# A change to a kernel

A Trainium2 kernel in Tile. Each change is traced through the code before it is run; then its result is given, and at the end why.

## The inputs

From the reference program:

~~~python
D_MODEL = 1024
BATCH = 1
SEQ = 2048
DEPTH = 1
GRID_W = 64
CTX_LEN = 256
D_MIX = D_MODEL
RET_DIM = 64
RET_WIDTH = D_MIX // 2
RET_HEADS = RET_WIDTH // RET_DIM
RWKV_DIM = 64
RWKV_WIDTH = D_MIX - RET_WIDTH
RWKV_HEADS = RWKV_WIDTH // RWKV_DIM
DECAY_LORA = 64
ICLR_LORA = 64
GATE_LORA = 128
CHUNK = 128
CONV_W = 3
N_EXPERTS = 16
EC_CAPACITY = 2
D_EXPERT = D_MODEL
ROPE_BASE = 10000.0
NORM_EPS = 1e-6
RWKV_GN_EPS = 64e-5
RET_COLS = 5 * RET_WIDTH
RWKV_SPLITS = (RWKV_WIDTH, RWKV_WIDTH, RWKV_WIDTH, DECAY_LORA, DECAY_LORA, ICLR_LORA, GATE_LORA, GATE_LORA)
RWKV_COLS = sum(RWKV_SPLITS)
D_IN = RET_COLS + RWKV_COLS
kernel_name = 'hybrid_retention_rwkv7_ecmoe_dit_layer'
_drawn_inputs = setup_inputs
def setup_inputs(seed: int = 0) -> dict:
    key = jax.random.key(seed)
    ks = jax.random.split(key, 24)
    nrm = lambda k, shape, s: s * jax.random.normal(k, shape, jnp.float32)
    L, D, W, E, F = DEPTH, D_MODEL, RWKV_WIDTH, N_EXPERTS, D_EXPERT
    return {
        'x': nrm(ks[0], (BATCH, SEQ, D), 1.0),
        'c': nrm(ks[1], (BATCH, D), 1.0),
        'ctx': nrm(ks[2], (BATCH, CTX_LEN, D), 1.0),
        'c_ctx': nrm(ks[3], (D,), 1.0),
        'w_mod': nrm(ks[4], (L, D, 6 * D), 0.5 * D ** -0.5),
        'b_mod': nrm(ks[5], (L, 6 * D), 0.02),
        'norm_gains': 1.0 + nrm(ks[6], (L, 4, D), 0.1),
        'w_in': nrm(ks[7], (L, D, D_IN), D ** -0.5),
        'rwkv_conv': jnp.array([0.3, 1.0, 0.3], jnp.float32)[None, :, None] + nrm(ks[8], (L, CONV_W, RWKV_COLS), 0.05),
        'rwkv_w0': jnp.linspace(-6.0, -1.0, W, dtype=jnp.float32) + nrm(ks[9], (L, 2, W), 0.1),
        'rwkv_w2': nrm(ks[10], (L, 2, DECAY_LORA, W), 0.5 * DECAY_LORA ** -0.5),
        'rwkv_a0': nrm(ks[11], (L, W), 0.1),
        'rwkv_a2': nrm(ks[12], (L, ICLR_LORA, W), 0.5 * ICLR_LORA ** -0.5),
        'rwkv_g2': nrm(ks[13], (L, 2, GATE_LORA, W), GATE_LORA ** -0.5),
        'rwkv_k_k': 0.85 + nrm(ks[14], (L, W), 0.05),
        'rwkv_k_a': 1.0 + nrm(ks[15], (L, W), 0.05),
        'rwkv_r_k': nrm(ks[16], (L, W), 0.1),
        'rwkv_lnx_w': 1.0 + nrm(ks[17], (L, W), 0.1),
        'rwkv_lnx_b': nrm(ks[18], (L, W), 0.02),
        'w_out': nrm(ks[19], (L, D_MIX, D), D_MIX ** -0.5),
        'w_router': nrm(ks[20], (L, D, E), D ** -0.5),
        'w_gate': nrm(ks[21], (L, E, D, F), D ** -0.5),
        'w_up': nrm(ks[22], (L, E, D, F), D ** -0.5),
        'w_down': nrm(ks[23], (L, E, F, D), F ** -0.5),
    }
def setup_inputs(seed=0):
    import zlib
    import numpy as np
    out = dict(_drawn_inputs(seed))
    spreads = {}
    factors = {'rwkv_lnx_b': 6.423}
    for name, (base, spread) in spreads.items():
        noise = np.random.default_rng([zlib.crc32(name.encode()), seed]).standard_normal(out[name].shape)
        drawn = base * np.exp(spread * noise) if base else spread * noise
        out[name] = __import__('jax').numpy.asarray(drawn.astype(out[name].dtype))
    for name, factor in factors.items():
        out[name] = (out[name] * factor).astype(out[name].dtype)
    return out
~~~

## The kernel

This version passes the check below. Parts that the changes do not touch are left out, as marked.

~~~python
from contextlib import ExitStack
import numpy as np
import concourse.bass as bass
import concourse.tile as tile
from concourse import mybir
from concourse._compat import with_exitstack
F32 = mybir.dt.float32
F32R = mybir.dt.float32r
BF16 = mybir.dt.bfloat16
I32 = mybir.dt.int32
AF = mybir.ActivationFunctionType
OP = mybir.AluOpType
AX = mybir.AxisListType
PSUM = bass.MemoryType.PSUM
D = 1024
T = 2048
TC = 256
HD = 64
W = 512
KT = 8
# ... lines 21 to 27 left out
def constants():
# ... lines 29 to 47 left out
    half = np.stack([(p % 32) < 16, (p % 32) >= 16], 1).astype(f)
# ... lines 49 to 61 left out
    same = p[:, None] // 8 == p[None, :] // 8
# ... lines 63 to 69 left out
def body(ctx: ExitStack, tc, a, out, scratch, stop=None, only=None):
    nc = tc.nc
    g = K()
    consts = ctx.enter_context(tc.tile_pool(name="consts", bufs=1))
    ident = consts.tile([128, 128], F32, name="ident")
# ... lines 75 to 89 left out
    g.r, g.nkk, g.b, g.km = (scratch(n, [4, 128, NTOK]) for n in ("s_r", "s_nkk", "s_b", "s_km"))
    g.sf, g.sb = (scratch(n, [4, 128, NTOK]) for n in ("s_sf", "s_sb"))
# ... lines 92 to 96 left out
    g.rb = scratch("s_rb", [T // 128, 128, 256])
# ... lines 98 to 104 left out
    def columns_phase():
        with ExitStack() as es:
# ... lines 107 to 109 left out
            u.wp = es.enter_context(tc.tile_pool(name="uw", bufs=2))
            u.pps = pps = es.enter_context(tc.tile_pool(name="up", bufs=1, space=PSUM))
# ... lines 112 to 124 left out
            for j in range(2):
                wm.append(pool.tile([128, KT, 256], F32, name="wm", bufs=2))
# ... lines 127 to 133 left out
            cv = a["rwkv_conv"].rearrange("l t n -> (l t) n")
# ... lines 135 to 154 left out
            def turned(tiles, n, k):
                pt = pps.tile([128, 512], F32, name="ht", bufs=2)
# ... lines 157 to 160 left out
                h = one.tile([128, 512], F32, name="hh", bufs=2)
# ... lines 162 to 178 left out
            def tiles_of(s, t0, m):
                src = ctx_d if s else x_d
                return [normed(src, 128, [(0, src[t0 + j:t0 + j + 128, :])]) for j in range(0, m, 128)]
            def new():
                return (big.tile([128, KT, WIDTH], F32R, name="hi"), big.tile([128, KT, WIDTH], F32R, name="lo"))
# ... lines 184 to 194 left out
            def store(s, t0, m, c, hi, lo):
# ... lines 196 to 210 left out
            pt = pps.tile([128, 512], F32, name="pz", bufs=2)
# ... lines 212 to 225 left out
            pt = pps.tile([128, 512], F32, name="pz", bufs=2)
            for j in range(8):
                if j >= 2:
                    wm.append(pool.tile([128, KT, 256], F32, name="wm", bufs=2))
# ... lines 230 to 238 left out
            pr = pps.tile([128, 512], F32, name="pz", bufs=2)
# ... lines 240 to 259 left out
            u.tp = es.enter_context(tc.tile_pool(name="ut", bufs=1))
# ... lines 261 to 264 left out
            for i, segs in enumerate(PARTS):
# ... lines 266 to 271 left out
                nxt = []
# ... lines 273 to 277 left out
    def mod_rows(u, pieces):
        for j in pieces:
            cols = slice(2048 + 256 * j, 2048 + 256 * j + 256)
            acc = u.tp.tile([128, 256], F32, name="macc")
            for k in range(KT):
# ... lines 283 to 288 left out
                else:
                    nc.vector.scalar_tensor_tensor(acc, w, u.csk[:, k, 0:1], acc, op0=OP.mult, op1=OP.add)
# ... lines 291 to 298 left out
    def u_cols(u, hi, lo, pieces, between):
        wp, tp, pps, lnb = u.wp, u.tp, u.pps, u.lnb
# ... lines 301 to 304 left out
        def weights(*cols):
            h = wp.tile([128, KT, 256], F32R, name="whi")
            l = wp.tile([128, KT, 256], F32R, name="wlo")
            n = sum(m for _, m in cols)
            for k in range(0, KT, 2):
# ... lines 310 to 314 left out
                nc.scalar.copy(out=h[:, k:k + 2, :n], in_=raw[:, :, :n])
                nc.vector.tensor_sub(l[:, k:k + 2, :n], raw[:, :, :n], h[:, k:k + 2, :n].bitcast(F32))
            return h, l
        def col_of(s, t0):
            return T + t0 if s else t0
        base_p = tp
        def conv(w, wc, m, pi, prow, dst):
            h, l = w
            s, t0, n, c0 = pieces[pi]
            for o in range(0, n, 256):
                ps = pps.tile([128, 258], F32, name="pu", bufs=3)
                cs_ = slice(c0 + o, c0 + o + 258)
                for k in range(KT):
                    for j, (x, y) in enumerate(((h, hi), (l, hi), (h, lo))):
# ... lines 329 to 331 left out
                d = dst[:m, o:o + 256]
# ... lines 333 to 335 left out
                nc.vector.scalar_tensor_tensor(t2[:m], ps[:m, 0:256], w_[0], t1[:m], op0=OP.mult, op1=OP.add)
                nc.vector.scalar_tensor_tensor(d, ps[:m, 2:258], w_[2], t2[:m], op0=OP.mult, op1=OP.add)
        iclr = tp.tile([128, 4, 768], F32, name="iclr")
        sub = ExitStack()
        tp = sub.enter_context(tc.tile_pool(name="ul", bufs=1, reuse_waits="tile"))
        lw = tp.tile([128, 2, W], F32, name="lw")
# ... lines 342 to 344 left out
        g2 = tp.tile([128, 2, W], F32, name="g2")
        nc.sync.dma_start(out=g2, in_=a["rwkv_g2"].rearrange("l t r n -> r (l t) n"))
        wt = weights((RET + 1536, 128), (RET + 1664, 64))
        for pi, (s, t0, n, _) in enumerate(pieces):
# ... lines 349 to 353 left out
            for hp in range(4):
                cs_ = slice(128 * hp, 128 * hp + 128)
                for d, dst in enumerate((g.sf, g.sb)):
                    ps = pps.tile([128, 512], F32, name="pz", bufs=2)
                    nc.tensor.matmul(ps[:, :n], lw[64 * d:64 * d + 64, 0, cs_], tw[64 * d:64 * d + 64, :n],
                                     start=True, stop=True)
                    sg = tp.tile([128, 512], F32, name="sg", bufs=3)
                    nc.scalar.activation(sg[:, :n], ps[:, :n], AF.Sigmoid,
                                         bias=prm[:, P_W0 + 4 * d + hp:P_W0 + 4 * d + hp + 1])
                    c = col_of(s, t0)
                    nc.scalar.dma_start(out=dst[hp, :, c:c + n], in_=sg[:, :n])
                ps = pps.tile([128, 512], F32, name="pz", bufs=2)
# ... lines 366 to 369 left out
        for pi, (s, t0, n, _) in enumerate(pieces):
            if s:
                continue
            for d in range(2):
                sg = tp.tile([128, 512], F32, name="sg", bufs=3)
                conv(wt, 128 * d, 128, pi, 14 + d, sg)
                nc.scalar.activation(sg[:, :n], sg[:, :n], AF.Sigmoid)
                for j in range(0, n, 128):
                    ps = pps.tile([128, 512], F32, name="pz", bufs=2)
                    nc.tensor.matmul(ps, sg[:, j:j + 128], g2[:, d, :], start=True, stop=True)
                    gt = tp.tile([128, 512], F32, name="gt", bufs=2)
                    nc.scalar.copy(out=gt, in_=ps)
                    nc.scalar.dma_start(out=g.g[d, t0 + j:t0 + j + 128, :], in_=gt)
        sub.close()
        sub = ExitStack()
        tp = sub.enter_context(tc.tile_pool(name="uk", bufs=1, reuse_waits="tile"))
# ... lines 386 to 388 left out
        for bi in range(0, 12, 2):
            if bi == 6:
                between()
            wt = weights(*[(RET + base[nm] + 128 * hp, 128) for nm, hp in blocks[bi:bi + 2]])
            for j in range(2):
                nm, hp = blocks[bi + j]
                if nm == "k":
                    kms[hp] = tp.tile([128, 768], F32, name="km")
                    rks[hp] = tp.tile([128, 768], F32, name="rk")
                for pi, (s, t0, n, _) in enumerate(pieces):
                    if nm == "r" and s:
                        continue
                    c = col_of(s, t0)
                    cv = tp.tile([128, 512], F32, name="cv", bufs=2)
                    conv(wt, 128 * j, 128, pi, base[nm] // 128 + hp, cv)
                    km = kms[hp][:, offs[pi]:offs[pi] + n]
                    if nm == "k":
                        k_piece(u, cv[:, :n], iclr[:, hp, offs[pi]:offs[pi] + n], km, hp, c, n, tp, pps)
                    elif nm == "r":
                        nc.sync.dma_start(out=g.r[hp, :, c:c + n], in_=cv[:, :n])
                        nc.vector.scalar_tensor_tensor(rks[hp][:, offs[pi]:offs[pi] + n], cv[:, :n],
                                                       prm[:, P_RK + hp:P_RK + hp + 1], km, op0=OP.mult, op1=OP.mult)
                    else:
                        hcols = slice(128 * hp, 128 * hp + 128)
                        major = lambda x: x.rearrange("(i p) c -> p i c", p=128)
                        ps = pps.tile([128, 4, 128], F32, name="pz", bufs=2)
                        for i in range(n // 128):
                            nc.tensor.matmul(ps[:, i, :], cv[:, 128 * i:128 * i + 128], centre, start=True, stop=True)
                        vt = tp.tile([128, 4, 128], F32, name="gt", bufs=2)
                        nc.scalar.copy(out=vt[:, :n // 128], in_=ps[:, :n // 128])
# ... lines 419 to 421 left out
                        ps = pps.tile([128, 512], F32, name="pz", bufs=2)
                        nc.tensor.matmul(ps[:, :n], blk, rks[hp][:, offs[pi]:offs[pi] + n], start=True, stop=True)
                        nc.vector.tensor_mul(cv[:, :n], ps[:, :n], cv[:, :n])
                        ps = pps.tile([128, 4, 128], F32, name="pz", bufs=2)
                        for i in range(n // 128):
                            nc.tensor.transpose(ps[:, i, :], cv[:, 128 * i:128 * i + 128], ident)
                        bt = tp.tile([128, 4, 128], F32, name="gt", bufs=2)
                        nc.vector.tensor_add(bt[:, :n // 128], ps[:, :n // 128],
                                             lnb[:, None, hcols].to_broadcast([128, n // 128, 128]))
                        nc.scalar.dma_start(out=major(g.bon[c:c + n, hcols]), in_=bt[:, :n // 128])
        sub.close()
    def k_piece(u, k, ic, km, hp, c, n, tp, pps):
        sq = tp.tile([128, 512], F32, name="sq", bufs=2)
        nc.scalar.activation(sq[:, :n], k, AF.Square, scale=prm[:, P_KK + hp:P_KK + hp + 1])
        ps = pps.tile([128, 512], F32, name="pz", bufs=2)
        nc.tensor.matmul(ps[:, :n], blk, sq[:, :n], start=True, stop=True)
        rn = tp.tile([128, 512], F32, name="rn", bufs=2)
        nc.scalar.activation(rn[:, :n], ps[:, :n], AF.Sqrt)
        nc.vector.tensor_scalar(rn[:, :n], rn[:, :n], 1e-12, None, op0=OP.max)
        nc.vector.reciprocal(rn[:, :n], rn[:, :n])
        nk = tp.tile([128, 512], F32, name="nk", bufs=2)
        nc.vector.scalar_tensor_tensor(nk[:, :n], k, u.nk_k[:, hp:hp + 1], rn[:, :n], op0=OP.mult, op1=OP.mult)
        nc.sync.dma_start(out=g.nkk[hp, :, c:c + n], in_=nk[:, :n])
        b = tp.tile([128, 512], F32, name="b", bufs=2)
        nc.vector.scalar_tensor_tensor(b[:, :n], nk[:, :n], -1.0, ic, op0=OP.mult, op1=OP.mult)
        nc.sync.dma_start(out=g.b[hp, :, c:c + n], in_=b[:, :n])
        t = tp.tile([128, 512], F32, name="sq", bufs=2)
        nc.vector.tensor_scalar(t[:, :n], ic, prm[:, P_KA + hp:P_KA + hp + 1], u.ka1[:, hp:hp + 1],
                                op0=OP.mult, op1=OP.add)
        nc.gpsimd.tensor_mul(km, t[:, :n], k)
        nc.sync.dma_start(out=g.km[hp, :, c:c + n], in_=km)
    if not only:
        columns_phase()
    if stop == "u":
        return
    C = 64
    NB = 256
    g.y = scratch("s_y", [2, T, W])
# ... lines 460 to 476 stand in the diff
            nc.gpsimd.memset(Dn, 0.0)
            nc.gpsimd.memset(Dt, 0.0)
            pc = pps.tile([128, 3, 2, 4, C], F32, name="pC", bufs=1)
            columns = ret_columns(es)
# ... lines 481 to 486 stand in the diff
            class Job:
# ... lines 488 to 549 stand in the diff
                    for q in range(2):
                        for b2 in range(2):
                            r0 = 64 * q + 32 * b2
                            src = ab[r0:r0 + 32, q].rearrange("p m h (y z t) -> p t y z (m h)", y=2, z=2)[:, :, b2]
                            nc.vector.transpose(out=xp[r0:r0 + 32].rearrange("p t j -> p (t j)"), in_=self.rev(src))
                    ma = one.tile([128, 16, 16], F32, name="ma")
                    rj = (lambda x: x[:, :, ::-1]) if d else (lambda x: x)
                    nc.vector.tensor_scalar(ma, rj(xp[:, :, 0:16]), half[:, 0:1], None, op0=OP.mult)
                    nc.vector.scalar_tensor_tensor(ma, rj(xp[:, :, 16:32]), half[:, 1:2], ma, op0=OP.mult, op1=OP.add)
# ... lines 559 to 565 stand in the diff
                                             dm[:, j:j + 1, 0:j + 1].to_broadcast(sh))
                        nc.gpsimd.tensor_add(dm[:, j + 1:16, 0:j + 1], dm[:, j + 1:16, 0:j + 1], tv)
# ... lines 568 to 691 stand in the diff
                    if i == 0:
                        t0, col = T, T
                        y0 = None
                    else:
# ... lines 696 to 717 stand in the diff
        pps = es.enter_context(tc.tile_pool(name="rps", bufs=1, space=PSUM))
        wv = w_in.rearrange("(k p) n -> p k n", p=128)
        rs = pool.tile([128, 20], F32, name="rs", bufs=1)
        nc.sync.dma_start(out=rs, in_=a["c_ret_small"])
        kdec = rs[:, 0:16].rearrange("p (d h) -> p d h", d=2)
        cdec = rs[:, 16:20, None].to_broadcast([128, 4, HD])
        H = [slice(0, 64), slice(64, 128)]
        hc = lambda h: slice(64 * h, 64 * h + 64)
        h8 = lambda x: x.rearrange("p (h e) -> p h e", e=HD)
        back = None
        def states(i, k, v, S):
            kx = pool.tile([128, W], F32, name="rt", bufs=1)
            for d, x in enumerate((kx, k)):
                nc.gpsimd.tensor_mul(h8(x), h8(k), kdec[:, d, :, None].to_broadcast([128, 8, HD]))
            yield
            ps = pps.tile([128, 2, 4, HD], F32, name="pr", bufs=1)
            for d in range(2):
                for h in range(8):
                    mm(ps[H[h % 2], d, h // 2, :], (kx, k)[d][:, hc(h)], v[:, hc(h)], start=True, stop=True)
            f = pool.tile([128, W], F32, name="ru")[:, 0:256]
            nc.scalar.copy(out=f.rearrange("p (s e) -> p s e", e=HD), in_=ps[:, 0])
            nc.sync.dma_start(out=g.kvf[i], in_=f)
            n = pool.tile([128, 4, HD], F32, name="rsb")
            if S is None:
                nc.vector.tensor_copy(n, ps[:, 1])
            else:
                nc.gpsimd.tensor_mul(n, S, cdec)
                nc.vector.tensor_add(n, n, ps[:, 1])
            if 1 <= i <= 16:
                nc.sync.dma_start(out=g.rb[i - 1], in_=n.rearrange("p s e -> p (s e)"))
            return n
        for j, kind in enumerate("qkvgg"):
            wh, wl = [], []
            for k in range(KT):
                raw = pool.tile([128, W], F32, name="rwr", bufs=2)
                nc.sync.dma_start(out=raw, in_=wv[:, k, W * j:W * j + W])
                wh.append(wp.tile([128, W], F32R, name="rwh"))
                wl.append(wp.tile([128, W], F32R, name="rwl"))
                nc.scalar.copy(out=wh[k], in_=raw)
                nc.vector.tensor_sub(wl[k], raw, wh[k].bitcast(F32))
            for i in range(17 if kind in "kv" else 15, -1, -1):
# ... lines 759 to 764 left out
                if kind == "v":
                    kt = pool.tile([128, W], F32, name="rkt", bufs=1)
                    nc.sync.dma_start(out=kt, in_=g.ret[128 * i:128 * i + 128, W:2 * W])
                ps = pps.tile([128, W], F32, name="pr", bufs=1)
                for k in range(KT):
                    for z, (x, y) in enumerate(((0, wh), (0, wl), (1, wh))):
                        mm(ps, h[:, x, k, :], y[k], start=(k == 0 and z == 0), stop=(k == KT - 1 and z == 2))
                        if k < KT - 1 or z < 2:
                            yield
                u = pool.tile([128, W], F32, name="ru")
                nc.scalar.activation(u, ps, AF.Silu if kind == "g" else AF.Copy)
                if rope is not None:
                    u4 = u.rearrange("p (h z d) -> p h z d", h=8, z=2)
                    t = pool.tile([128, W], F32, name="rt", bufs=1)
                    t4 = t.rearrange("p (h z d) -> p h z d", h=8, z=2)
                    for z in range(2):
                        nc.vector.tensor_mul(t4[:, :, z, :], u4[:, :, 1 - z, :],
                                             rope[:, None, 64 + 32 * z:96 + 32 * z].to_broadcast([128, 8, 32]))
                    nc.vector.tensor_mul(h8(u), h8(u), rope[:, None, 0:64].to_broadcast([128, 8, HD]))
                    nc.gpsimd.tensor_add(u, u, t)
                nc.sync.dma_start(out=g.ret[128 * i:128 * i + 128, W * j:W * j + W], in_=u)
                yield
                if kind == "v":
                    back = yield from states(i, kt, u, back)
                    yield
# ... lines 790 to 795 left out
    late = ctx.enter_context(tc.tile_pool(name="late", bufs=1))
    logits = late.tile([128, NT, 16], F32, name="logits")
    def out_phase():
        with ExitStack() as es:
            one = es.enter_context(tc.tile_pool(name="o1", bufs=1))
            two = es.enter_context(tc.tile_pool(name="o2", bufs=2))
            pps = es.enter_context(tc.tile_pool(name="op", bufs=1, space=PSUM))
            H = [slice(0, 64), slice(64, 128)]
            hc = lambda h: slice(64 * h, 64 * h + 64)
# ... lines 805 to 808 left out
            cdec = cd[:, :, None].to_broadcast([128, 4, HD])
# ... lines 810 to 814 left out
            lnw = one.tile([128, W], F32, name="lnw")
# ... lines 816 to 818 left out
            def weights():
                nc.scalar.dma_start(out=wr, in_=a["w_router"].rearrange("l (k p) e -> p (l k) e", p=128))
                wo = a["w_out"].rearrange("l (k p) n -> p (l k) n", p=128)
                for k in range(KT):
                    raw = one.tile([128, D], F32, name=("xt", "h2", "hT")[k % 3])
                    nc.scalar.dma_start(out=raw, in_=wo[:, k, :])
                    nc.scalar.copy(out=wh[:, k, :], in_=raw)
                    nc.vector.tensor_sub(wl[:, k, :], raw, wh[:, k, :].bitcast(F32))
                for i, (name, src) in enumerate((("gt", g.mod[0:1, :]), ("sh2", g.mod[1:2, :]), ("sc2", g.mod[2:3, :]))):
                    nc.scalar.dma_start(out=rows[name], in_=bcast(src, D))
# ... lines 829 to 833 left out
                nc.vector.scalar_tensor_tensor(rows["sc2"], rows["sc2"], 1.0, gain, op0=OP.add, op1=OP.mult)
# ... lines 835 to 838 left out
            def head_norm(x, eps):
                sq = one.tile([128, 2, W], F32, name="sq")
                nc.scalar.activation(sq, x, AF.Square)
                ss = two.tile([128, 16], F32, name="ss")
                nc.vector.tensor_reduce(ss, h16(sq), axis=AX.X, op=OP.add)
                rstd(ss, 1.0 / HD, eps)
                nc.vector.tensor_mul(h16(x), h16(x), ss[:, :, None].to_broadcast([128, 16, HD]))
            def advance(S, i):
                f = two.tile([128, 4, HD], F32, name="kvf")
# ... lines 848 to 855 left out
            class Chunk:
                def __init__(self, i):
                    self.i, self.r = i, slice(128 * i, 128 * i + 128)
                def turns(self):
                    u = one.tile([128, 2 * W], F32, name="qk")
                    nc.sync.dma_start(out=u, in_=g.ret[self.r, 0:2 * W])
                    self.T = []
                    for j, n in enumerate(("qT", "kT")):
                        ps = pps.tile([128, 4, 128], F32, name="pt", bufs=2)
                        for s in range(4):
                            turn(ps[:, s, :], u[:, W * j + 128 * s:W * j + 128 * s + 128], ident)
                        t = one.tile([128, 4, 128], F32, name=n)
                        nc.scalar.copy(out=t, in_=ps)
                        self.T.append(t)
                def scores(self):
                    qT, kT = self.T
                    self.qds = two.tile([128, 2, 4, 128], F32, name="qds")
                    nc.gpsimd.tensor_mul(self.qds.rearrange("p d s t -> p d (s t)"),
                                         qT.rearrange("p s t -> p (s t)")[:, None, :].to_broadcast([128, 2, 512]), qd)
                    self.sm = []
                    for hh in range(2):
                        ps = pps.tile([128, 4, 128], F32, name="pt", bufs=2)
                        for s in range(4):
                            mm(ps[:, s, :], kT[H[hh], s, :], qT[H[hh], s, :], start=True, stop=True)
                        self.sm.append(one.tile([128, 2, 4, 128], F32, name="sm", bufs=4))
                        nc.vector.tensor_mul(self.sm[hh], ps[:, None].to_broadcast([128, 2, 4, 128]), rm[:, :, hh])
                def loads(self):
                    r = self.r
                    u = two.tile([128, 3 * W], F32, name="vg")
                    nc.sync.dma_start(out=u, in_=g.ret[r, 2 * W:])
                    Sb = two.tile([128, 4, HD], F32, name="Sb")
                    nc.sync.dma_start(out=Sb.rearrange("p s e -> p (s e)"), in_=g.rb[self.i])
                    ys = two.tile([128, 2, W], F32, name="ys")
                    nc.sync.dma_start(out=ys, in_=g.y[:, r, :].rearrange("d p c -> p d c"))
                    bon = one.tile([128, W], F32, name="bon", bufs=2)
                    nc.sync.dma_start(out=bon, in_=g.bon[r, :])
                    gs = one.tile([128, 2, W], F32, name="gs")
                    nc.sync.dma_start(out=gs, in_=g.g[:, r, :].rearrange("d p c -> p d c"))
                    yr = one.tile([128, 2, W], F32, name="yr")
                    self.yr = yr
                    self.parts = (u, Sb, ys, bon, gs)
# ... lines 897 to 899 left out
                    py = pps.tile([128, 2, 512], F32, name="py", bufs=1)
# ... lines 901 to 1006 left out
    E_ = 16
    CAP = 256
    def moe_phase():
        with ExitStack() as es:
# ... lines 1011 to 1014 left out
            with tc.tile_pool(name="tk", bufs=1) as one, tc.tile_pool(name="tkp", bufs=1, space=PSUM) as pps:
# ... lines 1016 to 1031 left out
                row = one.tile([16, T], F32, name="row")
# ... lines 1033 to 1077 left out
                cum = one.tile([128, 256], F32, name="tcum")
# ... lines 1079 to 1094 left out
    def experts(es, aux, pos, slots):
        wp = es.enter_context(tc.tile_pool(name="ew", bufs=4))
        hp_ = es.enter_context(tc.tile_pool(name="eh", bufs=5))
        two = es.enter_context(tc.tile_pool(name="e2", bufs=2))
        pps = es.enter_context(tc.tile_pool(name="ep", bufs=1, space=PSUM))
# ... lines 1100 to 1151 left out
        for e in range(E_):
            hh = two.tile([128, KT, CAP], F32R, name="hh", bufs=1)
            hl = two.tile([128, KT, CAP], F32R, name="hl", bufs=1)
            for j in range(4):
                wg = split(gate_w[:, e, :, 256 * j:256 * j + 256], (KT, 256))
                wu = split(up_w[:, e, :, 256 * j:256 * j + 256], (KT, 256))
                for i in range(2):
# ... lines 1159 to 1162 left out
                    sg = two.tile([128, CAP], F32, name="sg")
# ... lines 1164 to 1171 left out
            nxt = choose(e + 1) if e + 1 < E_ else None
# ... lines 1173 to 1191 left out
    def final():
        with tc.tile_pool(name="fp", bufs=4) as pool, tc.tile_pool(name="f1", bufs=1) as one:
# ... lines 1194 to 1238 left out
~~~

## The check

Each version is built for the chip and then run in the instruction-level simulator with its race detector on. The run must end, and the outputs must be finite and agree with the reference within bounds. A version can fail by a data race, a semaphore race, a deadlock, NaN or inf, wrong values, a read of memory that it has not written, or a refusal by the build. The simulator fills memory that was never written with NaN and refuses most reads of bytes that still belong to an earlier tile. Tile gives a tile its slot at its first write; tiles of one tag take their slots in the order in which the code first writes them, while other ready work may be reordered; a deadlock over slots is found when the kernel is built.

## Change 1, to the kernel above

~~~diff
--- before.py
+++ after.py
@@ -460,17 +460,17 @@
     def in_order(op):
         return lambda *args, **kw: tc.keep_in_program_order(op(*args, **kw))
     mm, turn = in_order(nc.tensor.matmul), in_order(nc.tensor.transpose)
+    SLOTS = 14
     def rwkv():
         with ExitStack() as es:
             one = es.enter_context(tc.tile_pool(name="s1", bufs=1))
-            two = es.enter_context(tc.tile_pool(name="s2", bufs=2))
             pps = es.enter_context(tc.tile_pool(name="sp", bufs=1, space=PSUM))
             sc = one.tile([128, 642], F32, name="scan")
             nc.sync.dma_start(out=sc, in_=a["c_scan"])
             masks = [sc[:, 0:128], sc[:, 128:256]]
             offs = [sc[:, 256:320], sc[:, 320:384]]
             half, eye = sc[:, 384:386], sc[:, 386:642]
-            start = one.tile([128, 512], F32, name="start")
+            start = one.tile([128, 512], BF16, name="start")
             nc.vector.memset(start, 1.0)
             nc.vector.memset(start.rearrange("p (n t) -> p n t", t=C)[:, :, 0:1], 0.0)
             Dn, Dt = (one.tile([128, 16, 64], F32, name=n) for n in ("D", "Dt"))
@@ -481,6 +481,7 @@
             Z = [None, None]
             H = [slice(0, 64), slice(64, 128)]
             hc = lambda h: slice(64 * h, 64 * h + 64)
+            v16 = lambda x: x.rearrange("p (n t) -> p n t", t=C)
             def fill(n):
                 for _ in range(n):
                     next(columns, None)
@@ -488,62 +489,67 @@
                 def __init__(self, d, col, rows, store, is_ctx, last):
                     self.d, self.col, self.rows, self.store, self.ctx, self.last = d, col, rows, store, is_ctx, last
                     self.rev = (lambda x: x[:, ::-1]) if d else (lambda x: x)
-                def decays(self):
-                    d, col, rev = self.d, self.col, self.rev
-                    e_all, e_before, e_end = ((slice(0, 64), slice(1, 65), 0) if d else
-                                              (slice(1, 65), slice(0, 64), 64))
+                    self.o2 = (1, 0) if d else (0, 1)
+                def loads(self):
+                    d, col = self.d, self.col
                     def load(src, x):
                         nc.sync.dma_start(out=x.rearrange("p (h t) -> p h t", h=4),
                                           in_=src[:, :, col:col + NB].rearrange("h p t -> p h t"))
                         return x
-                    def new(name):
-                        return one.tile([128, 1024], F32, name=name)
-                    sg = load((g.sf, g.sb)[d], new("ls"))
-                    ar = two.tile([128, 2, 1024], F32, name="ar")
-                    load(g.nkk, ar[:, 0])
-                    b, km = load(g.b, new("lb")), load(g.km, new("lk"))
+                    self.cum = load((g.sf, g.sb)[d], one.tile([128, 1024], F32, name="cum"))
+                    self.ar = one.tile([128, 2, 1024], F32, name="ar", bufs=3)
+                    load(g.nkk, self.ar[:, 0])
                     if not self.ctx:
-                        load(g.r, ar[:, 1])
-                    cum = new("cum")
+                        load(g.r, self.ar[:, 1])
+                    self.bk = one.tile([128, 8, 4, C], F32, name="bk")
+                    for z in range(2):
+                        for src, o in ((g.b, 3 * z), (g.km, 1 + z)):
+                            for m in range(2):
+                                t0 = col + 128 * m + 64 * z
+                                nc.sync.dma_start(out=self.bk[:, m:8:2, o, :],
+                                                  in_=src[:, :, t0:t0 + C].rearrange("h p t -> p h t"))
+                def decays(self):
+                    d, rev, cum, ar, bk = self.d, self.rev, self.cum, self.ar, self.bk
+                    e_all, e_before, e_end = ((slice(0, 64), slice(1, 65), 0) if d else
+                                              (slice(1, 65), slice(0, 64), 64))
                     for i in range(2):
                         h5 = slice(512 * i, 512 * i + 512)
-                        nc.vector.tensor_tensor_scan(rev(cum[:, h5]), start, rev(sg[:, h5]), 0.0, OP.mult, OP.add)
+                        nc.vector.tensor_tensor_scan(rev(cum[:, h5]), start, rev(cum[:, h5]), 0.0, OP.mult, OP.add)
                     e = one.tile([128, 16, 65], F32, name="e")
                     nc.vector.memset(e[:, :, 64 - e_end:65 - e_end], 1.0)
-                    cv = cum.rearrange("p (n t) -> p n t", t=C)
+                    cv = v16(cum)
                     nc.scalar.activation(e[:, :, e_all], cv, AF.Exp, scale=-DECAY_RATE)
                     nc.scalar.activation(cv, cv, AF.Exp, scale=DECAY_RATE)
-                    self.w = two.tile([128, 4, 4], F32, name="w")
+                    self.w = one.tile([128, 4, 4], F32, name="w", bufs=3)
                     nc.vector.tensor_copy(self.w.rearrange("p s c -> p (s c)"), e[:, :, e_end])
-                    v16 = lambda x: x.rearrange("p (n t) -> p n t", t=C)
                     nc.vector.tensor_mul(v16(ar[:, 0]), v16(ar[:, 0]), e[:, :, e_before])
+                    v4 = lambda x: x.rearrange("p (n z t) -> p n z t", z=2, t=C)
+                    x = bk[:, :, 0:4:3, :]
+                    nc.vector.tensor_mul(x, x, v4(cum))
+                    x = bk[:, :, 1:3, :]
+                    nc.gpsimd.tensor_mul(x, x, v4(cum))
                     if not self.ctx:
                         nc.gpsimd.tensor_mul(v16(ar[:, 1]), v16(ar[:, 1]), e[:, :, e_all])
                     self.r = ar[:, 1].rearrange("p (s c t) -> p s c t", c=4, t=C)
                     self.av = ar.rearrange("p z (s c t) -> p s c z t", c=4, t=C)
-                    bk = one.tile([128, 8, 4, C], F32, name="bk")
-                    v4 = lambda x: x.rearrange("p (n z t) -> p n z t", z=2, t=C)
-                    e34 = v4(cum)
-                    nc.vector.tensor_mul(bk[:, :, 0:4:3, :], v4(b), e34)
-                    nc.gpsimd.tensor_mul(bk[:, :, 1:3, :], v4(km), e34)
                     self.bkv = bk.rearrange("p (s m) (q y) t -> p s m q (y t)", m=2, q=2)
-                def products(self, n):
                     self.ab = one.tile([128, 2, 2, 8, C], F32, name="ab")
-                    self.rb = two.tile([128, 2, 2, 8, C], F32, name="rb")
+                    self.rb = {}
+                def product(self, m, q):
                     mask = masks[self.d]
                     nz = 1 if self.ctx else 2
-                    for q in range(2):
-                        for m in range(2):
-                            ps = [pps.tile([128, 4, 128], F32, name="pA", bufs=2) for _ in range(2)]
-                            for s in range(4):
-                                for hh in range(2):
-                                    mm(ps[hh][:, s, 0:64 * nz], self.bkv[H[hh], s, m, q, :],
-                                       self.av[H[hh], s, 2 * m + q, 0:nz, :], start=True, stop=True)
-                            for z, dst in ((0, self.ab), (1, self.rb))[:nz]:
-                                for hh in range(2):
-                                    nc.vector.tensor_mul(dst[:, q, m, hh:8:2, :], ps[hh][:, :, 64 * z:64 * z + 64],
-                                                         mask[:, None, 64 * z:64 * z + 64].to_broadcast([128, 4, 64]))
-                            fill(n)
+                    if not self.ctx:
+                        self.rb[m, q] = one.tile([128, 8, C], F32, name="rb", bufs=9)
+                    ps = [pps.tile([128, 4, 128], F32, name="pA", bufs=2) for _ in range(2)]
+                    for s in range(4):
+                        for hh in range(2):
+                            mm(ps[hh][:, s, 0:64 * nz], self.bkv[H[hh], s, m, q, :],
+                               self.av[H[hh], s, 2 * m + q, 0:nz, :], start=True, stop=True)
+                    for z in range(nz):
+                        for hh in range(2):
+                            o = self.rb[m, q][:, hh:8:2, :] if z else self.ab[:, q, m, hh:8:2, :]
+                            nc.vector.tensor_mul(o, ps[hh][:, :, 64 * z:64 * z + 64],
+                                                 mask[:, None, 64 * z:64 * z + 64].to_broadcast([128, 4, 64]))
                 def diagonal(self):
                     d, ab = self.d, self.ab
                     xp = one.tile([128, 16, 32], F32, name="xp")
@@ -559,7 +565,7 @@
                     self.dm = dm = one.tile([128, 16, 16], F32, name="dm")
                     nc.gpsimd.tensor_copy(dm, eye.rearrange("p (t j) -> p t j", j=16))
                     for j in range(15):
-                        tmp = one.tile([128, 256], F32, name="dtmp", bufs=2)
+                        tmp = one.tile([128, 256], F32, name="dtmp")
                         tv = tmp[:, 0:(15 - j) * (j + 1)].rearrange("p (t c) -> p t c", c=j + 1)
                         sh = [128, 15 - j, j + 1]
                         nc.gpsimd.tensor_mul(tv, ma[:, j + 1:16, j:j + 1].to_broadcast(sh),
@@ -568,124 +574,126 @@
                     for q in range(2):
                         x = ab[H[q], q].rearrange("p m h t -> p (m h) t")
                         nc.gpsimd.tensor_mul(x, x, offs[d][H[q], None, :].to_broadcast([64, 16, 64]))
-                def spread(self):
-                    dx = one.tile([128, 2, 16, 16], F32, name="dx")
-                    for i in range(2):
-                        nc.vector.tensor_scalar(dx[:, i], self.dm, half[:, i:i + 1], None, op0=OP.mult)
-                    for dst, view in ((Dn, "p z t j -> p j z t"), (Dt, "p z t j -> p t z j")):
-                        for q in range(2):
-                            for b2 in range(2):
-                                r0 = 64 * q + 32 * b2
-                                o = dst[r0:r0 + 32].rearrange("p u (y z t) -> p t y z u", y=2, z=2)[:, :, b2]
-                                i_ = dx[r0:r0 + 32].rearrange(view)
-                                nc.vector.transpose(out=self.rev(o), in_=i_[:, :, :, ::-1] if self.d else i_)
-                def copies(self, n):
-                    self.uv = one.tile([128, 2, 2, W], F32, name="uv")
+                def spread(self, dst):
+                    if dst is Dn:
+                        self.dx = one.tile([128, 2, 16, 16], F32, name="xp")
+                        for i in range(2):
+                            nc.vector.tensor_scalar(self.dx[:, i], self.dm, half[:, i:i + 1], None, op0=OP.mult)
+                    for q in range(2):
+                        for b2 in range(2):
+                            r0 = 64 * q + 32 * b2
+                            o = dst[r0:r0 + 32].rearrange("p u (y z t) -> p t y z u", y=2, z=2)[:, :, b2]
+                            i_ = self.dx[r0:r0 + 32].rearrange("p z t j -> p j z t" if dst is Dn else "p z t j -> p t z j")
+                            nc.vector.transpose(out=self.rev(o), in_=i_[:, :, :, ::-1] if self.d else i_)
+                def values(self):
+                    self.uv = one.tile([128, 2, 2, W], F32, name="uv", bufs=2)
                     for q in range(2):
                         for m in range(2):
                             c = 2 * m + q
                             nc.sync.dma_start(out=self.uv[64 * (1 - q):64 * (1 - q) + 64, q, m, :],
                                               in_=self.rows[64 * c:64 * c + 64, :])
+                    self.bkt = {}
+                def copies_a(self):
                     self.at = one.tile([128, 2, 4, 128], F32, name="at")
                     for m in range(2):
                         ps = pps.tile([128, 4, 128], F32, name="pD", bufs=2)
                         for s in range(4):
                             turn(ps[:, s, :], self.av[:, s, 2 * m:2 * m + 2, 0, :], ident)
                         nc.scalar.copy(out=self.at[:, m], in_=ps)
-                    self.bkt = one.tile([128, 2, 2, 4, 128], F32, name="bkt")
-                    for q in range(2):
+                def copies_b(self, m, q):
+                    t = self.bkt[m, q] = one.tile([128, 4, 128], F32, name="bkt", bufs=7)
+                    ps = pps.tile([128, 4, 128], F32, name="pD", bufs=2)
+                    for s in range(4):
+                        turn(ps[:, s, :], self.bkv[:, s, m, q, :], ident)
+                    nc.scalar.copy(out=t, in_=ps)
+                def solve(self):
+                    ab, uv = self.ab, self.uv
+                    def unit(fn, m):
+                        ps = pps.tile([128, 8, C], F32, name="pD", bufs=2)
+                        for h in range(8):
+                            for q in range(2):
+                                fn(ps[H[q], h, :], q, h)
+                        return ps
+                    f0, qt, y = {}, {}, {}
+                    for m in range(2):
+                        ps = unit(lambda o, q, h: mm(o, ab[H[1 - q], q, m, h, :], uv[H[1 - q], q, m, hc(h)],
+                                                     start=True, stop=True), m)
+                        f0[m] = one.tile([128, 8, C], F32, name="f0", bufs=2)
+                        nc.scalar.copy(out=f0[m], in_=ps)
+                        yield
+                    for m in range(2):
+                        ps = unit(lambda o, q, h: mm(o, ab[H[q], q, m, h, :], Dn[H[q], 8 * m + h, :],
+                                                     start=True, stop=True), m)
+                        qt[m] = one.tile([128, 8, C], F32, name="qt", bufs=2)
+                        nc.scalar.copy(out=qt[m], in_=ps)
+                        yield
+                    for it in range(3):
                         for m in range(2):
-                            fill(n)
-                            ps = pps.tile([128, 4, 128], F32, name="pD", bufs=2)
-                            for s in range(4):
-                                turn(ps[:, s, :], self.bkv[:, s, m, q, :], ident)
-                            nc.scalar.copy(out=self.bkt[:, q, m], in_=ps)
-                def solve(self, n, between):
-                    ab, uv, at = self.ab, self.uv, self.at
-                    def units(fn, evac):
-                        for m in range(2):
-                            ps = pps.tile([128, 8, C], F32, name="pD", bufs=2)
-                            for h in range(8):
-                                for q in range(2):
-                                    fn(ps, q, m, h)
-                            evac(ps, m)
-                            fill(n)
-                    f0 = one.tile([128, 16, C], F32, name="f0")
-                    units(lambda ps, q, m, h: mm(ps[H[q], h, :], ab[H[1 - q], q, m, h, :], uv[H[1 - q], q, m, hc(h)],
-                                                 start=True, stop=True),
-                          lambda ps, m: nc.scalar.copy(out=f0[:, 8 * m:8 * m + 8, :], in_=ps))
-                    qt = one.tile([128, 16, C], F32, name="qt")
-                    units(lambda ps, q, m, h: mm(ps[H[q], h, :], ab[H[q], q, m, h, :], Dn[H[q], 8 * m + h, :],
-                                                 start=True, stop=True),
-                          lambda ps, m: nc.scalar.copy(out=qt[:, 8 * m:8 * m + 8, :], in_=ps))
-                    between()
-                    y = Dt
-                    for it in range(3):
-                        yn = one.tile([128, 16, C], F32, name="hy", bufs=2)
-                        units(lambda ps, q, m, h: mm(ps[H[q], h, :], qt[H[q], 8 * m + h, :], y[H[q], 8 * m + h, :],
-                                                     start=True, stop=True),
-                              lambda ps, m: nc.vector.tensor_add(yn[:, 8 * m:8 * m + 8, :], ps,
-                                                                 Dt[:, 8 * m:8 * m + 8, :]))
-                        y = yn
-                    def put_u(ps, m):
+                            if not it:
+                                y[m] = one.tile([128, 8, C], F32, name="hy", bufs=2)
+                            x = y[m] if it else Dt[:, 8 * m:8 * m + 8, :]
+                            ps = unit(lambda o, q, h: mm(o, qt[m][H[q], h, :], x[H[q], h, :], start=True, stop=True), m)
+                            nc.vector.tensor_add(y[m], ps, Dt[:, 8 * m:8 * m + 8, :])
+                            yield
+                    for m in range(2):
+                        ps = unit(lambda o, q, h: mm(o, y[m][H[q], h, :], f0[m][H[q], h, :], start=True, stop=True), m)
                         for q in range(2):
                             nc.scalar.copy(out=uv[H[q], q, m, :], in_=ps[H[q]].rearrange("p h t -> p (h t)"))
-                    units(lambda ps, q, m, h: mm(ps[H[q], h, :], y[H[q], 8 * m + h, :], f0[H[q], 8 * m + h, :],
-                                                 start=True, stop=True), put_u)
-                    self.pt = one.tile([128, 4, 4, C], F32, name="ptt")
-                    for q in range(2):
-                        ps = pps.tile([128, 2, 4, C], F32, name="pD", bufs=2)
-                        for m in range(2):
+                        yield
+                    self.pt = {}
+                    for m in self.o2:
+                        self.pt[m] = one.tile([128, 2, 4, C], F32, name="ptt", bufs=3)
+                        for q in range(2):
+                            ps = pps.tile([128, 4, 128], F32, name="pD", bufs=2)[:, :, 0:C]
                             for s in range(4):
                                 for hh in range(2):
-                                    mm(ps[H[hh], m, s, :], at[H[q], m, s, 64 * hh:64 * hh + 64],
-                                       y[H[q], 8 * m + 2 * s + hh, :], start=True, stop=True)
-                        nc.scalar.copy(out=self.pt[:, q:4:2], in_=ps)
-                        fill(n)
-                def chain(self, n):
+                                    mm(ps[H[hh], s, :], self.at[H[q], m, s, 64 * hh:64 * hh + 64],
+                                       y[m][H[q], 2 * s + hh, :], start=True, stop=True)
+                            nc.scalar.copy(out=self.pt[m][:, q], in_=ps)
+                        yield
+                def chain(self):
                     d, uv = self.d, self.uv
                     by_hh = lambda x: x.rearrange("p (s h t) -> p h s t", h=2, t=C)
                     pus, pys, pz = (pc[:, 0, 0], pc[:, 1, 0]), (pc[:, 1, 1], pc[:, 2, 0]), pc[:, 0, 1]
-                    o2 = (1, 0) if d else (0, 1)
-                    for m in o2:
-                        for q in o2:
+                    for m in self.o2:
+                        for q in self.o2:
                             c = 2 * m + q
                             z = Z[d]
                             if z is not None:
                                 for h in range(8):
                                     s, hh = h // 2, h % 2
-                                    mm(pus[hh][H[q], s, :], self.pt[H[hh], c, s, :], z[H[hh], s, :],
+                                    mm(pus[hh][H[q], s, :], self.pt[m][H[hh], q, s, :], z[H[hh], s, :],
                                        start=True, stop=True)
                                 for hh in range(2):
                                     x = by_hh(uv[H[q], q, m, :])[:, hh]
                                     nc.vector.tensor_add(x, pus[hh][H[q]], x)
-                                fill(n)
+                            yield
                             if not (self.last and c == (0 if d else 3)):
                                 for h in range(8):
                                     s, hh = h // 2, h % 2
-                                    mm(pz[H[hh], s, :], self.bkt[:, q, m, s, 64 * hh:64 * hh + 64],
+                                    mm(pz[H[hh], s, :], self.bkt[m, q][:, s, 64 * hh:64 * hh + 64],
                                        uv[:, q, m, hc(h)], start=True, stop=True)
-                                zn = one.tile([128, 4, C], F32, name=f"z{d}", bufs=3)
+                                zn = one.tile([128, 4, C], F32, name=f"z{d}", bufs=2)
                                 wb = self.w[:, :, c:c + 1].to_broadcast([128, 4, C])
                                 if z is None:
                                     nc.vector.tensor_mul(zn, pz, wb)
                                 else:
-                                    zt = one.tile([128, 4, C], F32, name="zt", bufs=2)
-                                    nc.vector.tensor_add(zt, pz, z)
-                                    nc.vector.tensor_mul(zn, zt, wb)
+                                    nc.vector.tensor_add(zn, pz, z)
+                                    nc.vector.tensor_mul(zn, zn, wb)
                                 Z[d] = zn
+                            yield
                             if not self.ctx:
                                 for h in range(8):
                                     s, hh = h // 2, h % 2
                                     o = pys[hh][H[q], s, :]
                                     mm(o, self.r[H[hh], s, c, :], z[H[hh], s, :], start=True, stop=False)
-                                    mm(o, self.rb[:, q, m, h, :], uv[:, q, m, hc(h)], start=False, stop=True)
-                            fill(n if not self.ctx else n + 4)
-                        if not self.ctx:
-                            yo = one.tile([128, W], F32, name="yo", bufs=2)
-                            for hh in range(2):
-                                nc.scalar.copy(out=by_hh(yo)[:, hh], in_=pys[hh])
-                            nc.sync.dma_start(out=self.store[128 * m:128 * m + 128, :], in_=yo)
+                                    mm(o, self.rb[m, q][:, h, :], uv[:, q, m, hc(h)], start=False, stop=True)
+                                if q == self.o2[1]:
+                                    yo = one.tile([128, W], F32, name="yo", bufs=2)
+                                    for hh in range(2):
+                                        nc.scalar.copy(out=by_hh(yo)[:, hh], in_=pys[hh])
+                                    nc.sync.dma_start(out=self.store[128 * m:128 * m + 128, :], in_=yo)
+                            yield
             jobs = []
             for i in range(9):
                 for d in range(2):
@@ -696,22 +704,53 @@
                         t0 = col = NB * (8 - i) if d else NB * (i - 1)
                         y0 = g.y[d, t0:t0 + NB, :]
                     jobs.append(Job(d, col, g.v[t0:t0 + NB, :], y0, i == 0, i == 8))
-            fill(24)
-            jobs[0].decays()
-            jobs[0].products(0)
-            jobs[0].diagonal()
+            def ahead(job):
+                r = {AT_DECAY: [job.decays], AT_DIAG: [job.diagonal]}
+                for i, (m, q) in enumerate((m, q) for m in job.o2 for q in job.o2):
+                    r.setdefault(AT_PROD + i, []).append(lambda m=m, q=q: job.product(m, q))
+                return r
+            rate = [0.0]
+            def fill_slot(x):
+                rate[0] += x
+                n = int(rate[0])
+                rate[0] -= n
+                fill(n)
+            fill(F_START)
+            jobs[0].loads()
+            first = ahead(jobs[0])
+            for i in sorted(first):
+                for f in first[i]:
+                    f()
+                fill(F_START)
+            chain = iter(())
             for j, job in enumerate(jobs):
                 nxt = jobs[j + 1] if j + 1 < len(jobs) else None
-                job.spread()
-                job.copies(F_COPY)
-                job.solve(F_SOLVE, nxt.decays if nxt else (lambda: None))
-                if nxt:
-                    nxt.products(F_PROD)
-                    nxt.diagonal()
-                job.chain(F_CHAIN)
+                side = ahead(nxt) if nxt else {}
+                job.values()
+                solve = job.solve()
+                for i in range(SLOTS):
+                    next(chain, None)
+                    if i == 0:
+                        job.spread(Dn)
+                        job.copies_a()
+                    if i == 1:
+                        job.spread(Dt)
+                    fill_slot(F_SLOT * F_CUT)
+                    next(solve)
+                    fill_slot(F_SLOT * (1 - F_CUT))
+                    if 1 <= i <= 4:
+                        job.copies_b(job.o2[(i - 1) // 2], job.o2[(i - 1) % 2])
+                    if i == 4 and nxt:
+                        nxt.loads()
+                    for f in side.get(i, []):
+                        f()
+                chain = job.chain()
+            for _ in chain:
+                fill(F_END)
             for _ in columns:
                 pass
-    F_COPY, F_SOLVE, F_PROD, F_CHAIN = 3, 4, 5, 4
+    AT_DECAY, AT_PROD, AT_DIAG = 5, 7, 11
+    F_START, F_SLOT, F_CUT, F_END = 12, 7.6, 0.5, 8
     def ret_columns(es):
         wp = es.enter_context(tc.tile_pool(name="rw", bufs=KT))
         pool = es.enter_context(tc.tile_pool(name="rp", bufs=2))
~~~

### Trace

**Step 1. Hunks in order.**
- Adds `SLOTS = 14`, drops pool `s2`, makes `start` BF16 and adds `v16`.
- `Job` gains `o2`. `loads` DMAs `cum`, `ar` (3 bufs) and `bk` directly; tags `ls`, `lb`, `lk` vanish.
- `decays` scans `cum` in place and multiplies `bk` in place; `w` gets 3 bufs.
- `product(m, q)` handles one PSUM pair; `rb` becomes 9 small tiles.
- `dtmp` drops to 1 buf. `spread` is split into Dn and Dt, with `dx` under tag `xp`.
- `values`, `copies_a` and `copies_b` replace `copies`. `uv` gets 2 bufs, `bkt` 7 small tiles.
- `solve` and `chain` become generators. `f0`, `qt`, `hy` are per m, `ptt` has 3 bufs, `z{d}` 2 bufs, `zt` is gone.
- The driver interleaves chain j-1, solve j and the preparation of j+1.

**Step 2. Do the generators get enough turns?** `solve` yields 2 (f0) + 2 (qt) + 6 (three `it` × two m) + 2 (u) + 2 (pt) = 14, equal to `SLOTS`, and `next(solve)` is called 14 times. The last call runs the second `pt` and stops at its yield, with nothing after it. `chain` yields 3 per chunk × 4 = 12. It runs in slots 0 to 11 of the next loop, and slot 12 meets the default of `next(chain, None)`. The last job's chain is drained by `for _ in chain`. No work is lost.

**Step 3. Layout of `bk`.** Formerly `v4(b)` sent b with z=0 to o=0 and z=1 to o=3, and km to o=1 and 2. The new pairs are `(g.b, 3 * z), (g.km, 1 + z)`: b at 0 and 3, km at 1 and 2. The row index is n = 2s+m, and `m:8:2` gives four rows for s=0..3. The source starts at `col + 128 * m + 64 * z`, 64 columns wide, so both sides are [128,4,64]. For m=1, z=1 that is col+192 to col+255, the end of NB=256. Eight DMAs cover all 32 blocks, so no NaN remains. The multiplies use `v4(cum)` after the positive Exp, as before.

**Step 4. Is the in-place scan legal and right?** `rev(cum[:, h5])` is both data1 and output, element for element at the same positions. Each output follows its own input, and no later input lies at a written address. This differs from the shifted overlap that the Trainium skill's VectorE page on perf modes warns of. `start` holds only 0 and 1, exact in BF16, and the output stays F32. The skill states no dtype pairing rule for the scan; it describes the ALU as fp32 internally, with stream elements converted on load. Half 1 restarts at 0.0, and `start` zeroes each 64 boundary. The values are unchanged.

**Step 5. Single-buffer tags.** Can a first write wait for a later reader?
- `cum(j+1)`: written in loop j slot 4; the last use of `cum(j)` was decays in loop j-1 slot 5.
- `bk(j+1)`: also slot 4. The last reader of `bk(j)` is the fourth `copies_b`, at i=4, coded before `nxt.loads()`. This is tight but ordered.
- `ab(j+1)`: the tile call is in slot 5, the first write in slot 7. `ab(j)` is last read by `qt` in slot 3.
- `at(j+1)`: slot 0 of loop j+1; `pt` read `at(j)` in slots 12 and 13 of loop j.
- `xp`: diagonal in slot 11, then `dx` in slot 0, read again by `spread(Dt)` in slot 1, then the next `xp` in slot 11. Both shapes hold 512 floats.
- `dm`: written slot 11, read slot 0. Dn: written slot 0, read 2 and 3. Dt: written slot 1, read 4 to 9.

**Step 6. Odd counts.** `bkt` tile k of job j+1 takes the slot of tile 4j+k-3. For k=3 that is the first tile of job j, read by chain in slot 1 of loop j+1 and overwritten in slot 4. For k=0..2 the victims belong to job j-1, already finished.

`rb` tile k of job j+2 takes 4j+k-1. For k=1 it writes in slot 8 over a tile read in slot 2; for k=2, slot 9 over slot 5; for k=3, slot 10 over slot 8, with chain coded first in each trip. For k=0 the victim was read in the preceding loop. Context jobs allocate no `rb`, which only shifts the start.

`ptt` tile k=1 of job j+1 is written in slot 13 over the first tile of job j, last read in slot 3. `ar(j+3)` and `w(j+3)` come in loop j+2, after chain j ended in loop j+1. `uv(j+2)` comes at the start of loop j+2, likewise after it. None forms a cycle.

**Step 7. State with two buffers.** The y phase still reads the old `z` after `Z[d] = zn`. Does a later zn take its slot too early? z0 is read in the y phase of c; z2 is first written in the z phase of c+1, later in code. Two suffice. The in-place `zn` multiply replaces `zt` exactly. For a context job z is None only at its first chunk, where `self.pt` is not read.

**Step 8. Solve arithmetic.** `y[m]` is overwritten by ps + Dt only after its matmuls, a tracked WAR. Each m depends only on its own half, so per-m updating equals the old whole update. `x[H[q], h, :]` on the sliced Dt equals the old index 8m+h. `pt[m][:, q]` equals the former c = 2m+q, and its bank slice `[:, :, 0:C]` is fully written by s and hh. The lambdas run at once, so late binding does no harm; the product lambda binds m and q as defaults.

**Step 9. PSUM.** pA 2 + pD 2 + pC 3 (6144 bytes) + `pr` 1 = 8 banks. In pC, `pus[1]` and `pys[0]` share a bank. The skill's PSUM page says a first matmul clears bits but not data; each pys group is an adjacent start/stop pair under `keep_in_program_order`, so the next pu phase cannot break it. `yo` is read after both q. GpSimd touches only SBUF operands. Each VectorE add has one PSUM input.

**Step 10. Space.** `s1`+`s2` before: 144072 bytes. After: 2568+1024+8192+4096+24576+8192+4160+192+8192+18432+2048+1024+1024+1024+16384+4096+14336+4096+4096+4096+6144+4096+4096 = 146184. Growth is 2112 bytes. The co-resident pools include left-out tiles (764 and earlier, consts), so the total cannot be formed. The printed part of the ret pools is large, which leaves some risk of refusal, though nothing printed proves it.

**Step 11. Names.** `two` has no remaining use in rwkv. `self.rb` and `self.ab` are set in decays (5) before products (7). `F_*` and `AT_*` are set in body; the call of `rwkv` is left out, but the old `F_*` names sat in the same place.

**Step 12. Forecast.** No wrong index, slot cycle or unwritten read was found. The riskiest new access is `bk(j+1)` written over a single slot by eight DMAs; it is closed by `copies_b` standing before `if i == 4 and nxt: nxt.loads()`. The main remaining doubt is SBUF space, then the mixed-dtype scan. A pass is expected.

Verdict before the run: it passes the check (chance of passing: 84 in 100).

### Result

The version passed the check.

## Why change 1 passed

A near version failed with a data race:

~~~text
PsumBankConflict: PSUM bank conflict (core 0): PE WRITE(pD_8467) and the earlier PE WRITE(pD_8467) both use PSUM bank 5, partitions 0-31, and nothing orders them: the earlier instruction is PE instruction #4311 and engine PE is only synchronized with PE instructions through #4278. PSUM collision: two Tensor Engine matmuls from different row tiles (stationary operands at SBUF partitions 0 and 64, tiling mode 64x64) write the same PSUM bank quadrant (partitions 0-63 and 0-63) without ordering. The PE array runs different row tiles of one tiling mode concurrently; on trn2 this is NRT error 1004 (PSUM_COLLISION) at 4 or more fp32 columns per matmul and silently wrong sums at 1-2 columns.
[cut]
~~~

From that version to this one:

~~~diff
--- before.py
+++ after.py
@@ -643,12 +643,12 @@
                     self.pt = {}
                     for m in self.o2:
-                        ps = pps.tile([128, 2, 4, C], F32, name="pD", bufs=2)
+                        self.pt[m] = one.tile([128, 2, 4, C], F32, name="ptt", bufs=3)
                         for q in range(2):
+                            ps = pps.tile([128, 4, 128], F32, name="pD", bufs=2)[:, :, 0:C]
                             for s in range(4):
                                 for hh in range(2):
-                                    mm(ps[H[hh], q, s, :], self.at[H[q], m, s, 64 * hh:64 * hh + 64],
+                                    mm(ps[H[hh], s, :], self.at[H[q], m, s, 64 * hh:64 * hh + 64],
                                        y[m][H[q], 2 * s + hh, :], start=True, stop=True)
-                        self.pt[m] = one.tile([128, 2, 4, C], F32, name="ptt", bufs=3)
-                        nc.scalar.copy(out=self.pt[m], in_=ps)
+                            nc.scalar.copy(out=self.pt[m][:, q], in_=ps)
                         yield
                 def chain(self):
~~~

The easiest place to break is the `pt` stage in `solve`. There the stationary operand `self.at[H[q], m, s, 64 * hh:64 * hh + 64]` takes its row tile from `q`, while the output half `H[hh]` is independent of `q`. Both values of `q` therefore write the same PSUM partitions.

The near version opened `ps = pps.tile([128, 2, 4, C], F32, name="pD", bufs=2)` once per `m`, which is one 2 KiB bank. With nothing read in between, row tiles at SBUF partitions 0 and 64 wrote one bank quadrant. The message names this: two PE writes to `pD_8467`, bank 5, "tiling mode 64x64".

The passing version opens `pD` inside `for q in range(2)`, as [128,4,128], a full bank. Each bank then receives one row tile, and a later `pD` tile in that slot waits until `nc.scalar.copy(out=self.pt[m][:, q], in_=ps)` has read it. The old kernel also opened a tile per `q`.

The rule stands in the message and in the Trainium skill's PSUM page: different row tiles of one tiling mode must not write one bank × quadrant unordered. `mm` keeps program order, which does not separate them. In `unit`, the two row tiles write different halves `H[q]`, hence different quadrants.

On a chip. No chip run of this version is shown, and a pass in the simulator leaves that open.

The trace in hindsight. Step 8 came closest to the deciding place: it checked that `pt[m][:, q]` matches the old index and that the slice is fully written, but not which row tile writes each bank. Step 9 counted banks (2 + 2 + 3 + 1 = 8, correct) and noted the one that `pus[1]` and `pys[0]` share, yet asked only about `has_written` bits. Step 12 therefore named `bk` as the riskiest access and missed the `pD` split. The sums in step 10 recount to 144072 and 146184. The pass settles its doubt about space, which rested on left-out tiles, and, for build and simulator, the BF16 `start` of step 4. Step 11 rested on the left-out call of `rwkv`.

To carry over. When matmuls that write one PSUM tile are regrouped, list for each bank and 32-partition quadrant the start partitions of the stationary operands; two different row tiles of one tiling mode there need separate tiles, or a wait or an explicit drain between them, since TensorE program order is not enough.
